# A change to a kernel

A Trainium2 kernel in raw Bass. Each change is traced through the code before it is run; then its result is given, and at the end why.

## The inputs

From the reference program:

~~~python
D_MODEL = 1024
BATCH = 1
SEQ = 512
DEPTH = 2
CHUNK = 64
N_MIXERS = 2
N_A_LAYERS = (DEPTH + 1) // 2
N_B_LAYERS = DEPTH // 2
SGU_CHUNK = 2 * CHUNK
SGU_HALF = D_MODEL
SGU_GROUPS = 16
SGU_GROUP_DIM = SGU_HALF // SGU_GROUPS
RWKV_HEAD_DIM = 64
RWKV_HEADS = D_MODEL // RWKV_HEAD_DIM
DECAY_LORA = 64
AAA_LORA = 64
GATE_LORA = 160
GN_EPS = 64e-5
N_SHIFT_MIX = 6
FFN_DIM = 2816
CONV_WIDTH = 3
RMS_EPS = 1e-6
GRID_W = 64
NORM_EPS = 1e-6
NA_HEADS = 8
NA_HEAD_DIM = 64
NA_WIDTH = NA_HEADS * NA_HEAD_DIM
NA_KH_MAX = 8
NA_KW = 16
SSD_D_INNER = D_MODEL
SSD_HEAD_DIM = 64
SSD_HEADS = SSD_D_INNER // SSD_HEAD_DIM
SSD_GROUPS = 4
SSD_STATE = 128
SSD_CONV = 4
SSD_CHUNK = 128
SSD_CONV_DIM = SSD_D_INNER + 2 * SSD_GROUPS * SSD_STATE
DT_MIN = 0.001
DT_MAX = 0.1
EVEN_SPLITS = [NA_WIDTH, 2 * NA_WIDTH, 3 * NA_WIDTH,
               3 * NA_WIDTH + SSD_D_INNER,
               3 * NA_WIDTH + SSD_D_INNER + SSD_CONV_DIM]
EVEN_MIX_WIDTH = NA_WIDTH + SSD_D_INNER
def setup_inputs(seed=0):
    out = dict(first_inputs(seed))
    for name, value in second_inputs(seed + 1).items():
        if name != "x":
            out[name + "_2"] = value
    return out
def setup_inputs(seed=0):
    import zlib
    import numpy as np
    out = dict(_drawn_inputs(seed))
    spreads = {}
    factors = {'sgu_g_v': 3.076,
     'rwkv_w1': 8.0,
     'rwkv_w2': 8.0,
     'rwkv_a1': 8.0,
     'rwkv_a2': 8.0,
     'rwkv_ln_b': 4.823,
     'na_q_norm_2': 8.0,
     'na_k_norm_2': 8.0,
     'na_rel_bias_2': 8.0,
     'ssd_conv_b_2': 5.096,
     'ssd_D_2': 7.26,
     'ssd_out_norm_2': 3.558,
     'odd_mix_norm_2': 8.0,
     'gqa_q_norm_2': 8.0,
     'gqa_k_norm_2': 8.0,
     'ffn_norm_2': 3.324}
    for name, (base, spread) in spreads.items():
        noise = np.random.default_rng([zlib.crc32(name.encode()), seed]).standard_normal(out[name].shape)
        drawn = base * np.exp(spread * noise) if base else spread * noise
        out[name] = __import__('jax').numpy.asarray(drawn.astype(out[name].dtype))
    for name, factor in factors.items():
        out[name] = (out[name] * factor).astype(out[name].dtype)
    return out
~~~

## The kernel

This version passes the check below. Parts that the changes do not touch are left out, as marked.

~~~python
from contextlib import ExitStack, contextmanager
import numpy as np
import concourse.bass as bass
from concourse import mybir
F32 = mybir.dt.float32
F32R = mybir.dt.float32r
ACT = mybir.ActivationFunctionType
ALU = mybir.AluOpType
AX = mybir.AxisListType.X
P = 128
T = 512
D = 1024
KD = D // P
CH = 128
NCH = T // CH
FFN = 2816
KF = FFN // P
HD = 64
NH = 16
R = 4
# ... lines 21 to 31 left out
def places(parts):
    at, out = 0, {}
    for name, n in parts:
        out[name] = at
        at += n
    return out, at
CONST_AT, CONST_COLS = places(CONST_PARTS)
VECTOR_AT, VECTOR_COLS = places(VECTOR_PARTS)
def build(nc, dram, out):
    with ExitStack() as whole:
        def sbuf(name, shape):
            return whole.enter_context(nc.sbuf_tensor(name, shape, F32))
        def alias(name, at, shape):
            return nc.alloc_sbuf_tensor_at(name, shape, F32R, offset=at)
        arena_at = -(-nc.sbuf_base // 32) * 32
        arena = sbuf("arena", [P, 64, T])
# ... lines 48 to 53 left out
        spare = nc.alloc_sbuf_tensor_at("spare", [P, 4, T], F32, offset=high_at)
        const = sbuf("const", [P, CONST_COLS])
        vec = sbuf("vec", [P, VECTOR_COLS])
        work = sbuf("work", [P, 4, T])
        rows = sbuf("rows", [P, 4, T])
        roots = sbuf("roots", [P, NCH * NH])
        small = sbuf("small", [P, 192])
        psum = whole.enter_context(nc.psum_tensor("psum", [P, 8, T], F32))
        slot_filled = [whole.enter_context(nc.semaphore(f"slot_filled{r}")) for r in range(R)]
        unit_done = whole.enter_context(nc.semaphore("unit_done"))
        unit_high = whole.enter_context(nc.semaphore("unit_high"))
        unit_low = whole.enter_context(nc.semaphore("unit_low"))
        input_scaled, input_high, input_low = (whole.enter_context(nc.semaphore(f"input_{n}")) for n in ("scaled", "high", "low"))
        phases = [0]
        @contextmanager
        def phase(*names):
            sems = [nc.alloc_semaphore(f"{n}_{phases[0]}") for n in names]
            phases[0] += 1
            with nc.Block() as block:
                yield block, *sems
            for s in sems:
                nc.gpsimd.sem_clear(s)
                nc.release_semaphore(s)
        seen = {}
        def rounded(start, n=8):
            if (start, n) not in seen:
                seen[start, n] = alias(f"rounded_{start}_{n}", arena_at + start * T * 4, [P, n, T])
            return seen[start, n]
        def two_parts(high_at, low_at, n=8):
            return lambda k: (rounded(high_at, n)[:, k, :], rounded(low_at, n)[:, k, :])
        def con(name, width=P, off=0, rows_=P):
            a = CONST_AT[name] + off
            return const[0:rows_, a:a + width]
        def col(name, i=0, n=1, rows_=slice(0, P)):
# ... lines 88 to 95 left out
        def flat(x):
            return x.rearrange("p a t -> p (a t)")
        def span(i, n):
            return flat(arena[:, i:i + n, :])
        ORDER = ["sgu_in", "sgu_out", "up0", "down0", "rwkv_r", "rwkv_k", "rwkv_v", "rwkv_o", "up1", "down1",
# ... lines 101 to 106 left out
        class Stream:
# ... lines 108 to 115 left out
            def place(self, r):
                m, part = divmod(r, len(self.parts))
                k0, nk = self.parts[part]
                return m, k0, nk, part == len(self.parts) - 1
# ... lines 120 to 129 left out
        def load_unit(sp, st, g, r):
            m, k0, nk, _ = st.place(r)
# ... lines 132 to 136 left out
        def load_stream(sp, name):
# ... lines 138 to 145 left out
            at = ORDER.index(name) + 1
            if at < len(ORDER):
                for r in range(R):
                    sp.wait_ge(unit_done, st.first + st.units - R + r + 1)
                    load_unit(sp, Stream(ORDER[at]), 0, r)
        class Inputs:
# ... lines 152 to 159 left out
            def high(self, act):
                for i in range(self.n):
                    if self.gain:
                        act.wait_ge(input_scaled, self.scaled_before + i + 1)
                    nc.scalar.activation(self.parts(i)[0], self.whole_tile(i), ACT.Copy).then_inc(input_high, 1)
# ... lines 165 to 181 left out
        def products(pe, name, rhs, taken, inputs=None):
            st = Stream(name)
            def body(g):
                for r in range(st.body):
                    m, k0, nk, last = st.place(r)
# ... lines 187 to 189 left out
                    for k in range(nk):
# ... lines 191 to 193 left out
                        blk = slice(k * P, (k + 1) * P)
# ... lines 195 to 199 left out
                        mm = nc.tensor.matmul(psum[:, m, :], ring_low[:, r % R, blk], x_high,
                                              start=False, stop=end)
                    mm.then_inc(unit_done, 1)
            loop(pe, st.groups, body)
        def split_high(act, st, g, r):
            nk = st.place(r % st.body)[2]
# ... lines 206 to 209 left out
            nc.scalar.activation(high_r[:, r % HIGHS, 0:nk * P], ring[:, r % R, 0:nk * P], ACT.Copy).then_inc(unit_high, 1)
# ... lines 211 to 278 left out
        def split_tiles(n, src, parts):
            with phase("high_done", "low_done") as (block, high_done, low_done):
                @block.scalar
                def _(act):
                    for i in range(n):
                        nc.scalar.activation(parts(i)[0], src(i), ACT.Copy).then_inc(high_done, 1)
# ... lines 285 to 290 left out
        def norm(src, dst, n, gather, spread, gain, scale, guard, guard_op, parts=None, squares_ready=False):
            with phase("squared", "summed", "guarded", "rooted", "inverted", "spread_done", "scaled", "high_done",
# ... lines 293 to 298 left out
                def _(act):
# ... lines 300 to 305 left out
                    for i in range(n if parts and not leave else 0):
                        act.wait_ge(scaled, i + 1)
                        nc.scalar.activation(parts(i)[0], rows[:, 2 + i % 2, :], ACT.Copy).then_inc(high_done, 1)
# ... lines 309 to 449 left out
        def swiglu(layer):
            inputs = ffn_input(lambda i: col("ffn2_g", layer * KD + i))
            name = f"up{layer + 2}"
            with phase("gated", "multiplied", "taken", "hidden_high", "hidden_low") as \
# ... lines 454 to 465 left out
                def _(act):
                    def read(g, r, done):
# ... lines 468 to 471 left out
                        else:
                            nc.scalar.activation(work[:, r // 2, :], psum[:, r, :], ACT.Copy).then_inc(taken, 2)
# ... lines 474 to 497 left out
        def sgu():
# ... lines 499 to 502 left out
            with phase("taken", "ws_loaded", "masked") as (block, taken, ws_loaded, masked):
# ... lines 504 to 511 left out
                def _(dve):
                    split_and_read(dve, "sgu_in", split_low, inputs=inputs)
                    dve.wait_ge(ws_loaded, 16)
                    nc.vector.tensor_tensor(wcv, wcv, con("le").unsqueeze(1).to_broadcast([P, NH, P]),
                                            ALU.mult).then_inc(masked, 1)
# ... lines 517 to 547 left out
        def rwkv():
            XN, XX, MX, RR, KK, VV, WW, AA = (8 * i for i in range(8))
# ... lines 550 to 556 left out
            with phase("loaded", "shifted") as (block, loaded, shifted):
                @block.sync
                def _(sp):
                    sp.dma_start(span(RR, 5)[:, 0:8 * 288], dram["lora1"]).then_inc(loaded, 16)
# ... lines 561 to 581 left out
            with phase("mixed", "mix_used", "kept", "cleared", "first_mixed", "mixed_high", "mixed_low") as \
                    (block, mixed, mix_used, kept, cleared, first_mixed, mixed_high, mixed_low):
                @block.vector
                def _(dve):
                    for n, (which, _) in enumerate(LOW_RANK):
                        for i in range(KD):
# ... lines 588 to 590 left out
                            if n == 0:
                                mix(0, i, AA).then_inc(first_mixed, 1)
                @block.tensor
                def _(pe):
                    for n, (which, parts) in enumerate(LOW_RANK):
                        for k in range(KD):
                            pe.wait_ge(mixed, n * KD + k + 1)
                            for at, m, row, _ in parts:
                                mm = nc.tensor.matmul(psum[0:m, row, :], lw1[:, k, at:at + m], arena[:, MX + k, :],
                                                      start=(k == 0), stop=(k == KD - 1))
                            mm.then_inc(mix_used, 1)
# ... lines 602 to 608 left out
                def _(pool):
                    nc.gpsimd.memset(rows[HD:P, 0:2, :], 0.0).then_inc(cleared, 1)
                    pool.wait_ge(cleared, 1)
                    part(pool, VV, AA, first_mixed, mixed_high, mixed_low)
            for name, dst, high, low, ahead in (("rwkv_r", RR, VV, AA, (2, WW, MX)), ("rwkv_k", KK, WW, MX, (3, XN, AA)),
                                                ("rwkv_v", VV, XN, AA, None)):
                with phase("mixed", "mixed_high", "mixed_low", "taken") as (block, mixed, mixed_high, mixed_low, taken):
# ... lines 616 to 619 left out
                    def _(dve):
                        def mix_ahead(g, m, done):
                            which, _, to = ahead
                            mix(which, g * R + m, to).then_inc(mixed, 1)
# ... lines 624 to 628 left out
                    def _(act):
                        def read(g, m, done):
                            done()
                            nc.scalar.activation(tile_of(arena, g * R + (m + dst)), psum[:, m, :], ACT.Copy).then_inc(taken, 1)
# ... lines 633 to 638 left out
            with phase("loaded_w", "loaded_a", "cleared", "summed", "kept") as (block, loaded_w, loaded_a, cleared, summed, kept):
                @block.vector
                def _(dve):
                    for w in (w2, a2):
                        nc.vector.memset(w[HD:P, :], 0.0).then_inc(cleared, 1)
# ... lines 644 to 647 left out
                jobs = [(w2, 0, WW, "w0", m) for m in range(KD)] + [(a2, 1, AA, "a0", m) for m in range(KD)]
                @block.tensor
                def _(pe):
                    for n, (w, row, dst, bias, m) in enumerate(jobs):
                        if m == 0:
                            pe.wait_ge(loaded_a if n else loaded_w, 16)
                            pe.wait_ge(cleared, 2 if n else 1)
# ... lines 655 to 659 left out
                def _(act):
                    for n, (w, row, dst, bias, m) in enumerate(jobs):
# ... lines 662 to 664 left out
            with phase("scaled") as (block, scaled):
                @block.vector
                def _(dve):
                    for i in range(KD):
                        nc.vector.tensor_scalar(arena[:, XN + i, :], arena[:, KK + i, :], col("k_k", i), None,
# ... lines 670 to 677 left out
            with phase("tmp_done", "k_done", "rk_done", "bonus_scaled", "summed", "scanned", "mid_done", "centred", "less") as \
                    (block, tmp_done, k_done, rk_done, bonus_scaled, summed, scanned, mid_done, centred, less):
                @block.vector
                def _(dve):
                    for i in range(KD):
                        if i >= 4:
                            dve.wait_ge(k_done, i - 3)
                        nc.vector.tensor_scalar(work[:, i % 4, :], arena[:, AA + i, :], -1.0, col("k_a", i),
                                                ALU.add, ALU.mult).then_inc(tmp_done, 1)
                        for c in range(NCH):
                            s = slice(c * CH, (c + 1) * CH)
                            nc.vector.tensor_tensor_scan(arena[:, XX + i, s], con("ones"), arena[:, WW + i, s], 0.0,
                                                         ALU.mult, ALU.add).then_inc(scanned, 1)
                        dve.wait_ge(tmp_done, i + 1)
                        nc.vector.scalar_tensor_tensor(out=arena[:, KK + i, :], in0=work[:, i % 4, :], scalar=1.0,
                                                       in1=arena[:, KK + i, :], op0=ALU.add, op1=ALU.mult).then_inc(k_done, 1)
# ... lines 694 to 697 left out
                    nc.vector.tensor_tensor(sums, sums, small[:, 0:32].unsqueeze(2).to_broadcast([P, 32, CH]),
                                            ALU.subtract).then_inc(centred, 1)
                    dve.wait_ge(centred, 1)
                    nc.vector.tensor_tensor(whole_of(WW), whole_of(XX), whole_of(WW), ALU.subtract).then_inc(less, 1)
# ... lines 702 to 704 left out
                def _(pool):
                    for i in range(KD):
                        m = arena[:, MX + i, :]
                        pool.wait_ge(k_done, i + 1)
                        nc.gpsimd.tensor_tensor(m, arena[:, RR + i, :], arena[:, KK + i, :], ALU.mult).then_inc(rk_done, 1)
                @block.scalar
                def _(act):
                    for i in range(KD):
                        act.wait_ge(rk_done, i + 1)
                        nc.scalar.activation(arena[:, MX + i, :], arena[:, MX + i, :], ACT.Copy, scale=col("r_k", i)).then_inc(bonus_scaled, 1)
                @block.tensor
                def _(pe):
                    pe.wait_ge(bonus_scaled, KD)
                    for c in range(NCH):
                        for i in range(KD):
                            mm = nc.tensor.matmul(psum[:, 0, c * NH + 2 * i:c * NH + 2 * i + 2],
                                                  arena[:, MX + i, c * CH:(c + 1) * CH], con("halves", 2),
                                                  start=True, stop=True)
                    mm.then_inc(summed, 1)
            with phase("b_done", "e1", "e2", "e3", "mids", "hats", "ends", "bonus_kept") as \
                    (block, b_done, e1, e2, e3, mids, hats, ends, bonus_kept):
                @block.scalar
                def _(act):
# ... lines 728 to 730 left out
                    nc.scalar.activation(whole_of(WW), whole_of(WW), ACT.Exp, scale=-EXP_HALF).then_inc(e3, 1)
                    nc.scalar.activation(small[:, 96:128], small[:, 0:32], ACT.Exp, scale=-EXP_HALF).then_inc(mids, 1)
                @block.gpsimd
                def _(pool):
                    nc.gpsimd.tensor_tensor(whole_of(AA), whole_of(XN), whole_of(AA), ALU.mult).then_inc(b_done, 1)
                @block.vector
                def _(dve):
                    dve.wait_ge(e1, 1)
                    nc.vector.tensor_tensor(whole_of(RR), whole_of(RR), whole_of(MX), ALU.mult).then_inc(hats, 1)
# ... lines 740 to 742 left out
                    nc.vector.tensor_tensor(whole_of(KK), whole_of(KK), whole_of(XX), ALU.mult).then_inc(hats, 1)
                    dve.wait_ge(e3, 1)
                    nc.vector.scalar_tensor_tensor(out=whole_of(WW), in0=whole_of(WW), scalar=-1.0, in1=whole_of(XN),
                                                   op0=ALU.mult, op1=ALU.mult).then_inc(hats, 1)
                    dve.wait_ge(b_done, 1)
                    nc.vector.tensor_tensor(whole_of(AA), whole_of(AA), whole_of(XX), ALU.mult).then_inc(hats, 1)
# ... lines 749 to 755 left out
            yt = whole_of(VV).rearrange("p (c f) -> p c f", c=NCH)
            bufs = []
            for s in (XN, XX):
                w = whole_of(s)
                bufs.append(dict(
                    m=w[:, 0:2048].rearrange("p (k h t) -> p k h t", k=4, h=4),
                    x=w[:, 2048:3072].rearrange("p (k h t) -> p k h t", k=2, h=4),
                    xf=w[:, 2048:3072], lb=w[:, 3072:3584].rearrange("p (h t) -> p h t", h=4),
                    t1=w[:, 3584:4096].rearrange("p (h t) -> p h t", h=4), t1f=w[:, 3584:4096]))
            wf = flat(work[:, :, :])
            bk, z, sa = wf[:, 0:512], wf[:, 512:768], wf[:, 768:1024]
            padded = flat(spare[:, 0:2, :]).rearrange("p (w i e t) -> p w i e t", w=2, i=2, e=2)
            state = flat(spare[:, 2:4, :]).rearrange("p (i f) -> p i f", i=KD)
            AB, RB, AK, RK = range(4)
            KINDS = (AB, 4, RB, AK, RK)
            LEVELS, UNITS, LAST = 6, 4 * NCH, 4 * (NCH - 1)
            def per_head(ap):
                return ap.unsqueeze(1).to_broadcast([P, 4, P])
            def place(u):
                return u // 4, slice(u // 4 * CH, (u // 4 + 1) * CH), 2 * (u % 4)
            with phase("cleared", "padded_done", "scored", "masked", "first_inv", "ones_added", "lb_ready", "t1_done", "t1_kept",
                       "p_done", "pt_done", "x_added", "xt_added", "bk_turned", "bk_kept", "z_done", "z_kept", "sa_done",
                       "sa_kept", "y_done", "y_kept", "s_done", "s_added", "s_kept") as \
                    (block, cleared, padded_done, scored, masked, first_inv, ones_added, lb_ready, t1_done, t1_kept,
                     p_done, pt_done, x_added, xt_added, bk_turned, bk_kept, z_done, z_kept, sa_done,
                     sa_kept, y_done, y_kept, s_done, s_added, s_kept):
                @block.tensor
                def _(pe):
                    def score(u, n):
                        c, cs, i0 = place(u)
                        kind, job = KINDS[n], 5 * u + n
                        if n == 0:
                            pe.wait_ge(padded_done, 4 * (u + 1))
                        if job >= 2:
                            pe.wait_ge(masked, job - 1)
                        for j in range(4):
                            mine = padded[:, 1 if kind in (AK, RK) else 0, j // 2, j % 2, :]
                            other = arena[:, (RR if kind in (RB, RK) else WW) + i0 + j // 2, cs]
                            lhs, rhs = (other, mine) if kind == 4 else (mine, other)
                            mm = nc.tensor.matmul(psum[:, 3 + job % 2, j * P:(j + 1) * P], lhs, rhs, start=True, stop=True)
                        mm.then_inc(scored, 1)
                    def corrections_in(u):
                        c, cs, i0 = place(u)
                        if 0 < u <= LAST:
                            pe.wait_ge(s_kept, 2 * u)
                        if c < NCH - 1:
                            for w, slot in enumerate((AA, KK)):
                                for i in range(2):
                                    tr = nc.tensor.transpose(psum[:, 5, (2 * w + i) * P:(2 * w + i + 1) * P],
                                                             arena[:, slot + i0 + i, cs], con("ident"))
                            tr.then_inc(bk_turned, 1)
                        pe.wait_ge(masked, 5 * u + 5)
                        if c:
                            pe.wait_ge(s_kept, 2 * (u - 3))
                        for j in range(4):
                            if c and j % 2 == 0:
                                nc.tensor.matmul(psum[:, 6, j * HD:(j + 2) * HD], arena[:, WW + i0 + j // 2, cs],
                                                 state[:, i0 + j // 2, :], start=True, stop=False)
                            mm = nc.tensor.matmul(psum[:, 6, j * HD:(j + 1) * HD], bufs[u % 2]["m"][:, AK, j, :],
                                                  values(u, j), start=(c == 0), stop=(c == 0 or j % 2 == 1))
                        mm.then_inc(z_done, 1)
# ... lines 817 to 819 left out
                    def corrections(u):
                        pe.wait_ge(z_kept, u + 1)
                        pe.wait_ge(xt_added, LEVELS * (u + 1))
                        for j in range(4):
                            mm = nc.tensor.matmul(psum[:, 6, 4 * HD + j * HD:4 * HD + (j + 1) * HD],
                                                  bufs[u % 2]["x"][:, 1, j, :], z[:, j * HD:(j + 1) * HD], start=True, stop=True)
                        mm.then_inc(sa_done, 1)
                    def output(u):
                        c, cs, i0 = place(u)
# ... lines 829 to 831 left out
                        for j in range(4):
                            if c and j % 2 == 0:
                                nc.tensor.matmul(psum[:, 7, j * HD:(j + 2) * HD], arena[:, RR + i0 + j // 2, cs],
                                                 state[:, i0 + j // 2, :], start=True, stop=False)
                            o = psum[:, 7, j * HD:(j + 1) * HD]
                            nc.tensor.matmul(o, bufs[u % 2]["m"][:, RB, j, :], sa[:, j * HD:(j + 1) * HD], start=(c == 0), stop=False)
                            mm = nc.tensor.matmul(o, bufs[u % 2]["m"][:, RK, j, :], values(u, j), start=False,
                                                  stop=(c == 0 or j % 2 == 1))
                        mm.then_inc(y_done, 1)
                    def change(u):
                        if u >= LAST:
                            return
                        pe.wait_ge(bk_kept, u + 1)
                        for i in range(2):
                            o = psum[:, 5, i * P:(i + 1) * P]
                            nc.tensor.matmul(o, bk[:, i * P:(i + 1) * P], sa[:, i * P:(i + 1) * P], start=True, stop=False)
                            mm = nc.tensor.matmul(o, bk[:, (2 + i) * P:(3 + i) * P], values(u, 2 * i, 2), start=False, stop=True)
                        mm.then_inc(s_done, 1)
                    def fill(u, l, late):
                        if u and l < 3:
                            step = {(0, 0): corrections_in, (1, 0): corrections, (2, 0): output, (2, 1): change}.get((l, late))
                            if step:
                                step(u - 1)
                        if u + 1 < UNITS and 3 <= l and not (l == 5 and late):
                            score(u + 1, 2 * (l - 3) + late)
                    for n in range(5):
                        score(0, n)
                    for u in range(UNITS):
                        x = bufs[u % 2]["x"]
                        for l in range(LEVELS):
                            pe.wait_ge(lb_ready, LEVELS * u + l + 1)
                            if l == 0:
                                pe.wait_ge(ones_added, u + 1)
                            else:
                                pe.wait_ge(x_added, 5 * u + l)
                            for j in range(4):
                                mm = nc.tensor.matmul(psum[:, 0, j * P:(j + 1) * P], bufs[u % 2]["lb"][:, j, :],
                                                      x[:, 0, j, :], start=True, stop=True)
                            mm.then_inc(t1_done, 1)
                            fill(u, l, 0)
                            pe.wait_ge(t1_kept, LEVELS * u + l + 1)
                            if u or l:
                                pe.wait_ge(xt_added, LEVELS * u + l)
                            for which in ((1, 2) if l < 5 else (2,)):
                                for j in range(4):
                                    t1, xt = bufs[u % 2]["t1"][:, j, :], x[:, 1, j, :]
                                    lhs, rhs = (xt, t1) if which == 1 else (t1, xt)
                                    mm = nc.tensor.matmul(psum[:, which, j * P:(j + 1) * P], lhs, rhs, start=True, stop=True)
                                mm.then_inc(p_done if which == 1 else pt_done, 1)
                            fill(u, l, 1)
                    for step in (corrections_in, corrections, output):
                        step(UNITS - 1)
                @block.scalar
                def _(act):
                    def pad(u, e):
                        c, cs, i0 = place(u)
                        if u:
                            act.wait_ge(scored, 5 * u)
                        ps = slice(e * HD, (e + 1) * HD)
                        for w, slot in enumerate((AA, KK)):
                            nc.scalar.activation(padded[ps, w, :, e, :], arena[ps, slot + i0:slot + i0 + 2, cs],
                                                 ACT.Copy).then_inc(padded_done, 1)
                    act.wait_ge(cleared, 1)
                    pad(0, 0)
                    pad(0, 1)
                    for u in range(UNITS):
                        for l in range(LEVELS):
                            act.wait_ge(t1_done, LEVELS * u + l + 1)
                            nc.scalar.activation(bufs[u % 2]["t1f"], psum[:, 0, :], ACT.Copy).then_inc(t1_kept, 1)
                            if l == 0 and 0 < u <= LAST:
                                act.wait_ge(bk_turned, u)
                                nc.scalar.activation(bk, psum[:, 5, :], ACT.Copy).then_inc(bk_kept, 1)
                            if l in (1, 2) and u + 1 < UNITS:
                                pad(u + 1, l - 1)
                @block.vector
                def _(dve):
                    def mask(u, n):
                        kind, job = KINDS[n], 5 * u + n
                        if n == 0 and u >= 2:
                            dve.wait_ge(y_done, u - 1)
                        dve.wait_ge(scored, job + 1)
                        by = con("pair_low") if kind == 4 else con("lt") if kind in (AB, AK) else con("le")
                        to = bufs[u % 2]["x"][:, 0] if kind == 4 else bufs[u % 2]["m"][:, kind]
                        nc.vector.tensor_tensor(to, psum[:, 3 + job % 2, :].rearrange("p (h t) -> p h t", h=4), per_head(by),
                                                ALU.mult).then_inc(masked, 1)
                    def keep_z(u):
                        dve.wait_ge(z_done, u + 1)
                        nc.vector.tensor_copy(z, psum[:, 6, 0:4 * HD]).then_inc(z_kept, 1)
                    def keep_sa(u):
                        dve.wait_ge(sa_done, u + 1)
                        nc.vector.tensor_copy(sa, psum[:, 6, 4 * HD:8 * HD]).then_inc(sa_kept, 1)
                    def keep_y(u):
                        dve.wait_ge(y_done, u + 1)
                        q = u % 4
                        nc.vector.tensor_copy(yt[:, u // 4, q * 4 * HD:(q + 1) * 4 * HD], psum[:, 7, 0:4 * HD]).then_inc(y_kept, 1)
                    def keep_state(u):
                        if u >= LAST:
                            return
                        c, cs, i0 = place(u)
                        dve.wait_ge(s_done, u + 1)
                        dve.wait_ge(y_done, u + 1)
                        for e in range(2):
                            ps, f = slice(e * HD, (e + 1) * HD), slice(e * HD, (e + 1) * HD)
                            s0 = state[ps, i0:i0 + 2, f]
                            new = psum[ps, 5, 0:2 * P].rearrange("p (i f) -> p i f", i=2)[:, :, f]
                            sc = scl[ps, i0:i0 + 2, c:c + 1].to_broadcast([HD, 2, HD])
# ... lines 938 to 943 left out
                    def fill(u, l, late):
                        if u and l < 3:
                            step = {(0, 0): keep_z, (1, 0): keep_sa, (2, 0): keep_y, (2, 1): keep_state}.get((l, late))
                            if step:
                                step(u - 1)
                        if u + 1 < UNITS and 3 <= l and not (l == 5 and late):
                            mask(u + 1, 2 * (l - 3) + late)
                    for n in range(5):
                        mask(0, n)
                    for u in range(UNITS):
# ... lines 954 to 962 left out
                    for step in (keep_z, keep_sa, keep_y):
                        step(UNITS - 1)
                @block.gpsimd
                def _(pool):
                    def first_blocks(u):
                        b = bufs[u % 2]
                        pool.wait_ge(masked, 5 * u + 1)
                        nc.gpsimd.tensor_tensor(b["x"][:, 1], b["m"][:, AB], per_head(con("levels")), ALU.mult).then_inc(first_inv, 1)
                        pool.wait_ge(first_inv, u + 1)
                        pool.wait_ge(masked, 5 * u + 2)
                        x8 = b["xf"].rearrange("p (h t) -> p h t", h=8)
                        nc.gpsimd.tensor_tensor(x8, x8, con("ident").unsqueeze(1).to_broadcast([P, 8, P]),
                                                ALU.add).then_inc(ones_added, 1)
                    nc.gpsimd.memset(flat(spare[:, :, :]), 0.0).then_inc(cleared, 1)
                    first_blocks(0)
                    for u in range(UNITS):
                        b = bufs[u % 2]
                        for l in range(LEVELS):
                            if l:
                                pool.wait_ge(t1_done, LEVELS * u + l)
                            nc.gpsimd.tensor_tensor(b["lb"], b["m"][:, AB], per_head(con("levels", P, (l + 1) * P)),
                                                    ALU.mult).then_inc(lb_ready, 1)
                        if u + 1 < UNITS:
# ... lines 986 to 989 left out
            with phase("g2_loaded", "mean_sum", "mean_done", "less_mean", "squared", "var_sum", "var_done", "rooted",
# ... lines 991 to 999 left out
                def _(dve):
# ... lines 1001 to 1004 left out
                    nc.vector.tensor_tensor(yw, yw, m2.unsqueeze(2).to_broadcast([P, 64, HD]), ALU.subtract).then_inc(less_mean, 1)
# ... lines 1006 to 1012 left out
                    nc.vector.tensor_tensor(yw, yw, m1.unsqueeze(2).to_broadcast([P, 64, HD]), ALU.mult).then_inc(done, 1)
                @block.gpsimd
                def _(pool):
                    vw = whole_of(MX).rearrange("p (j f) -> p j f", f=HD)
                    nc.gpsimd.tensor_tensor(vw, vw, small[:, 128:192].unsqueeze(2).to_broadcast([P, 64, HD]), ALU.mult).then_inc(done, 1)
# ... lines 1018 to 1023 left out
            def take(eng, j, bank):
                i = j // 2
                if j % 2 == 0:
                    return nc.scalar.activation(arena[:, RR + i, :], bank, ACT.Identity, bias=col("ln_b", i), scale=col("ln_w", i))
                return nc.vector.tensor_copy(arena[:, KK + i, :], bank)
            transposes(2 * KD, lambda j, b: (yt, vt)[j % 2][:, b, (j // 2) * P:(j // 2 + 1) * P], take)
            with phase("summed", "gated", "added") as (block, summed, gated, added):
# ... lines 1031 to 1039 left out
                def _(dve):
                    for m in range(KD):
                        y = arena[:, RR + m, :]
                        nc.vector.tensor_tensor(y, y, arena[:, KK + m, :], ALU.add).then_inc(added, 1)
# ... lines 1044 to 1046 left out
            parts = two_parts(WW, RR)
            add_projection("rwkv_o", parts, Inputs(KD, lambda i: arena[:, RR + i, :], parts))
        def attention(units, sb, pr, pt, bias, before):
# ... lines 1050 to 1052 left out
            with phase("scored", "biased", "maxed", "negated", "expd", "turned", "pt_kept", "pv_done", "inverted",
# ... lines 1054 to 1059 left out
                def _(pe):
                    for i in range(n + 3):
                        if i < n:
                            if i >= 4:
                                pe.wait_ge(biased if bias else expd, i - 3)
                            nc.tensor.matmul(psum[:, i % 4, :], units[i][0], units[i][1], start=True, stop=True).then_inc(scored, 1)
# ... lines 1066 to 1074 left out
                        if i >= 3:
# ... lines 1076 to 1079 left out
                            for b in range(4):
                                mm = nc.tensor.matmul(psum[:, 6 + u % 2, 0:HD], pt[u % 2][:, b * P:(b + 1) * P],
                                                      units[u][2](b), start=(b == 0), stop=(b == 3))
                            mm.then_inc(pv_done, 1)
                @block.scalar
                def _(act):
                    for i in range(n + 1):
# ... lines 1087 to 1096 left out
                        if i >= 1:
# ... lines 1098 to 1101 left out
                            nc.scalar.activation(pt[u % 2], psum[:, 4 + u % 2, :], ACT.Copy).then_inc(pt_kept, 1)
                @block.vector
                def _(dve):
                    def maximum(i):
                        dve.wait_ge(scored, i + 1)
# ... lines 1107 to 1137 left out
        def key_halves(keys, first):
            with phase("zeroed", "copied") as (block, zeroed, copied):
# ... lines 1140 to 1144 left out
                def _(dve):
                    for n, (e, t) in enumerate(keys):
                        ps = slice(e * HD, (e + 1) * HD)
                        nc.vector.tensor_copy(arena[ps, first + n, :], arena[ps, t, :]).then_inc(copied, 1)
        def even_in():
            XN, Q, Z, XS = 0, 8, 20, 28
# ... lines 1151 to 1158 left out
            with phase("taken", "biased", "tap0", "tap1", "tap3", "wdt_loaded", "dt_done", "dt_kept") as \
# ... lines 1160 to 1165 left out
                def _(pe):
                    products(pe, name, two_parts(XN, XNL), taken, inputs)
                    pe.wait_ge(wdt_loaded, 16)
                    for c in range(NCH):
                        for k in range(2 * KD):
                            x = two_parts(XN, XNL)(k % KD)[k // KD]
                            mm = nc.tensor.matmul(psum[:, 4, c * 32:(c + 1) * 32], x[:, c * CH:(c + 1) * CH].bitcast(F32),
                                                  wdt[:, k % KD, :], start=(k == 0), stop=(k == 2 * KD - 1))
                    mm.then_inc(dt_done, 1)
                @block.scalar
                def _(act):
                    def read_copy(g, r, done):
                        done()
                        nc.scalar.activation(tile_of(arena, g * R + (r + Q)), psum[:, r, :], ACT.Copy).then_inc(taken, 1)
# ... lines 1180 to 1207 left out
            U, DT, AC, TM = (rows[:, 3, 128 * a:128 * (a + 1)] for a in range(4))
# ... lines 1209 to 1233 left out
            with phase("summed", "totalled", "kept", "doubled", "turned", "picked", "zeroed", "high_done", "low_done", "rest",
# ... lines 1235 to 1238 left out
                def _(pe):
                    for c in range(NCH):
                        for back in range(2):
                            d = slice(c * 32 + back * 16, c * 32 + back * 16 + 16)
                            mm = nc.tensor.matmul(psum[:, 0, d], con("ge") if back else con("le"), U[:, d], start=True, stop=True)
                    mm.then_inc(summed, 1)
# ... lines 1245 to 1264 left out
                def _(act):
                    nc.scalar.activation(SUM_PARTS[64:P], vec[64:P, 0:T], ACT.Copy, scale=0.0).then_inc(zeroed, 1)
                    act.wait_ge(turned, 1)
                    nc.scalar.activation(SUM_PARTS[0:64], psum[0:64, 1, :], ACT.Copy).then_inc(high_done, 1)
# ... lines 1269 to 1273 left out
        def ssd():
            XN, Z, XS, BT, CT, XT = 0, 20, 28, 36, 40, 44
# ... lines 1276 to 1283 left out
            def masked(grp, back):
# ... lines 1285 to 1296 left out
            UNITS = 32
            with phase("spread_done", "argued", "argued_back", "expd", "weighted", "dtx_done", "source_done", "inside_done", "y_kept",
# ... lines 1299 to 1304 left out
                def _(pe):
# ... lines 1306 to 1311 left out
                    def products_bc(grp):
                        if grp:
                            pe.wait_ge(state_kept, 2 * grp)
                        for i in range(NCH):
                            s = slice(i * P, (i + 1) * P)
                            mm = nc.tensor.matmul(psum[:, 4, s], arena[:, BT + grp, s], arena[:, CT + grp, s], start=True, stop=True)
                        mm.then_inc(bc_done, 1)
# ... lines 1319 to 1322 left out
                    def inside(u):
# ... lines 1324 to 1328 left out
                        for i in range(NCH):
                            mm = nc.tensor.matmul(psum[:, 2 + h % 2, i * HD:(i + 1) * HD], work[:, u % 4, i * P:(i + 1) * P],
                                                  dtx(u)[:, i, :], start=(back == 0 and i == 0), stop=(back == 1 and i == NCH - 1))
                        mm.then_inc(inside_done, 1)
                    def states(grp):
# ... lines 1334 to 1336 left out
                        for k in range(3):
                            if k == 2:
                                pe.wait_ge(first_kept, grp + 1)
                            for back, x in ((0, xt), (1, yt)):
                                i = 3 - k if back else k
                                mm = nc.tensor.matmul(psum[:, 4 + k % 2, back * GW:(back + 1) * GW], b_tokens[:, i * P:(i + 1) * P],
                                                      x[:, i, grp * GW:(grp + 1) * GW], start=True, stop=True)
                            mm.then_inc(state_done, 1)
                    def bring(n):
# ... lines 1346 to 1349 left out
                        for back in range(*directions(j)):
                            mm = nc.tensor.matmul(psum[:, 6 + n % 2, back * GW:(back + 1) * GW], arena[:, CT + grp, j * P:(j + 1) * P],
                                                  state_after[2 - j if back else j - 1][:, back * GW:(back + 1) * GW],
                                                  start=True, stop=True)
                        mm.then_inc(brought, 1)
# ... lines 1355 to 1435 left out
                def _(act):
                    def keep_b(grp):
# ... lines 1438 to 1440 left out
                        nc.scalar.activation(b_tokens, psum[:, 5, :], ACT.Copy).then_inc(b_kept, 1)
                    def keep(h):
                        act.wait_ge(inside_done, 2 * h + 2)
                        act.wait_ge(state_done, 3 * (h // 4 + 1))
                        nc.scalar.activation(yt[:, :, h * HD:(h + 1) * HD], psum[:, 2 + h % 2, 0:4 * HD]
                                             .rearrange("p (c f) -> p c f", c=NCH), ACT.Copy).then_inc(y_kept, 1)
# ... lines 1447 to 1559 left out
        def gqa():
            XN, Q, K, V, COS, SIN, VT, OT = 0, 8, 16, 18, 20, 21, 22, 24
# ... lines 1562 to 1747 left out
~~~

## The check

Each version is built for the chip and then run in the instruction-level simulator with its race detector on. The run must end, and the outputs must be finite and agree with the reference within bounds. A version can fail by a data race, a semaphore race, a deadlock, NaN or inf, wrong values, a read of memory that it has not written, or a refusal by the build. The simulator fills memory that was never written with NaN and refuses most reads of bytes that still belong to an earlier tile. The race detector takes semaphore waits and drains, with what follows from them, as order. Queue order serves between TensorE's matmuls and transposes, except in the row-tile case below; on another engine it does not order a compute instruction's write after an earlier compute instruction's read, whatever the distance. It also counts as data races, when nothing orders them, two engines on one PSUM bank and 32-partition quadrant, reads included; two matmuls from different row tiles of one tiling mode into one bank and quadrant; and two Pool instructions in which different Q7 cores both read or both write the same 16 partitions, the cores being counted from each operand's start partition. A wait on an engine's compute instruction covers its earlier compute instructions. Most reads of SBUF or PSUM bytes last written under another tensor's name are refused, padding included.

## Change 1, to the kernel above

~~~diff
--- before.py
+++ after.py
@@ -69,7 +69,7 @@
         def phase(*names):
             sems = [nc.alloc_semaphore(f"{n}_{phases[0]}") for n in names]
             phases[0] += 1
-            with nc.Block() as block:
+            with nc.Block(no_gpsimd_drain=True) as block:
                 yield block, *sems
             for s in sems:
                 nc.gpsimd.sem_clear(s)
~~~

### Trace

1. The diff has one hunk. In `phase`, `with nc.Block() as block:` becomes `with nc.Block(no_gpsimd_drain=True) as block:`. It touches the end of every block opened through `phase`. No buffer, bank, shape, index or printed semaphore count changes. After the block, `nc.gpsimd.sem_clear(s)` and `nc.release_semaphore(s)` stay.

2. What could depend on a Pool drain? Among other things, bytes that Pool reads or writes in one phase and another engine touches in the next, and semaphores that Pool increments and that `nc.gpsimd.sem_clear(s)` then clears. Pool work that another engine awaits inside the same block does not depend on it.

3. Work awaited inside the block. In the k_a phase, Pool writes MX tiles with `.then_inc(rk_done, 1)`. ACT waits `rk_done` at 1, then 5 in the middle, then 8 at i = 7, so all eight writes are covered. In the exp phase, Pool's single write of AA incs `b_done`, and DVE runs `dve.wait_ge(b_done, 1)` before multiplying AA. Both are closed by waits.

4. The scan phase. The Pool memset of `spare` incs `cleared`, and ACT runs `act.wait_ge(cleared, 1)` before `pad(0, 0)`. For `lb_ready`, PE waits LEVELS * u + l + 1: 1 at u = 0, l = 0, then 48 at u = 7, l = 5, and 96 at u = 15, l = 5. Pool makes 16 * 6 = 96 increments. `ones_added` is waited up to 16. Pool's final multiplication is thus awaited by PE itself.

5. Work that crosses the edge. In the low-rank phase Pool runs `part(pool, VV, AA, first_mixed, mixed_high, mixed_low)`, and the first trip of the next loop is `("rwkv_r", RR, VV, AA, ...)`, whose products take VV and AA as high and low. The semaphores `mixed_high` and `mixed_low` belong to the earlier phase. The PE lines printed there wait on `mixed` only, so no printed wait orders Pool's last tile before PE's reads in the next phase. The body of `part` is left out.

6. Similarly, in the group-norm phase Pool rewrites `vw`, a view of MX, with `.then_inc(done, 1)`. The following `transposes` call reads `yt` and `vt`. The binding of `vt` and any wait on `done` are left out. These handovers rest on the block's end.

7. Does the block's end still order them? The option removes Pool's separate drain, but nothing in its name removes the meeting of the engines. All engines must still leave one block before the next starts, and Pool takes part in that with a signal that the others wait for. The all-engine barrier is described as drain plus wait across five engines, so the signal comes from a draining meeting. The check also says that a wait on an engine's compute instruction covers its earlier compute instructions; likewise, if the signal comes from a drain, a wait on Pool's signal takes in the `part` writes and the MX multiplication.

8. A caution to step 7: the Trainium skill's PSUM page states that an increment on a trailing nop is not a completion signal, while one on a drain is. Were the meeting a bare sequencer signal, step 5 would be a data race on AA between Pool and PE. The printed lines do not expand the block's end, so this remains the open risk.

9. Semaphore clears. `nc.gpsimd.sem_clear(s)` runs on Pool after the block. Waits by other engines on `s` stand before those engines' signals, and those engines keep their drains, so their increments are complete. Pool's own increments, for example on `mixed_low`, stand before Pool's meeting signal, so the same ordering covers them.

10. DMA. The loads printed with a phase semaphore go through `sp.dma_start`, for example span(RR, 5) with `loaded`, so their descriptors come from the hardware path. The skill's DMA page ties software descriptor generation to GpSimd-issued transfers, and no printed line issues one from Pool. A drain of that path has nothing printed to wait for.

11. Pool against Pool across blocks. The memset of `rows[HD:P, 0:2, :]` starts at partition 64 and is followed by `pool.wait_ge(cleared, 1)`, inside its own block. That wait closes this pair of differing core ranges.

12. Weighing. No cycle, capacity or value changes. The riskiest access is PE's read of VV and AA in `rwkv_r` after Pool's `part`; what closes it is the engine meeting at the end of the `with nc.Block(...)` body, whose wait covers Pool's earlier instructions. A data race there is the alternative if that meeting does not count as completion. The forecast is a pass, with moderate confidence.

Verdict before the run: it passes the check (chance of passing: 60 in 100).

### Result

The version failed with a data race.

~~~text
RaceCondition: Single-core race (core 0)
READ(work) without proper synchronization with prior op WRITE(work) which is Pool instruction #20, but this READ is only synchronized with Pool instructions through #19.
Prior Instruction I-1169 :  PL TensorTensor wait:S[squares_summed_7]>=6 out=[dt.float32@work_set+1024:[[2048, 128], [1, 512]]] in=[dt.float32@work_set+1024:[[2048, 128], [1, 512]], dt.float32@work_set+512:[[2048, 128], [1, 512]]] op=AluOpType.add  update:S[squares_summed_7]++1
Current Instruction I-1516 :  PE Matmult out=[dt.float32@psum_set+2048:[[4096, 128], [1, 512]]] in=[dt.float32@work_set+1024:[[2048, 128], [1, 512]], dt.float32@const_set+1536:[[3430, 128], [1, 128]]] start_tensor_calc=True stop_tensor_calc=True tile_size=(128, 128) tile_position=(0, 0)  update:S[summed_8]++1
~~~

## Why change 1 failed

Another version passed the same check. Against the failing version (the hunks that bear on the fault; 5 others are left out):

~~~diff
--- before.py
+++ after.py
@@ -69,7 +69,7 @@
         def phase(*names):
             sems = [nc.alloc_semaphore(f"{n}_{phases[0]}") for n in names]
             phases[0] += 1
-            with nc.Block(no_gpsimd_drain=True) as block:
+            with nc.Block() as block:
                 yield block, *sems
             for s in sems:
                 nc.gpsimd.sem_clear(s)
~~~

The change opens every phase with `nc.Block(no_gpsimd_drain=True)`. In the message, Pool's I-1169 adds two `work` tiles in place and increments `squares_summed_7`. PE's I-1516 then reads the same bytes, `work_set+1024`, with update `summed_8`. The suffix is `phases[0]`, so the two instructions sit in phases 7 and 8; the add is phase 7's and the matmul the next phase's. The Pool add itself waits `squares_summed_7>=6`. No wait on its own increment reaches PE, so only the block's end could order it.

The deciding rule comes from the check and the message: waits and drains count as order. The message says PE is synchronized with Pool "only ... through #19" while the write is #20. Pool's meeting signal at the block's end, with no drain before it, therefore does not cover Pool's last instruction.

Hunk 1 of the repair restores `with nc.Block() as block:`, whose drain orders that write before the next block. This cures the fault; the other edits have no part in it.

On a chip the hazard is likely real: the PSUM page says a sequencer increment may fire while engine work is in flight, and a drain or an engine-attached increment signals completion. Whether stale bytes would actually be read was not run.

The trace in hindsight. Step 7 went wrong: "the signal comes from a draining meeting" and a wait on Pool's signal "takes in the `part` writes". It took the meeting to drain every engine, although the flag `no_gpsimd_drain=True` names a Pool drain that is removed, and the run shows that the meeting that remains does not cover Pool's last write. Step 12 repeats the error: it says that the meeting's wait covers Pool's earlier instructions, and it rests the pass on that. Step 8 had the right rule for this write, that an increment on a trailing nop, without a drain, is no completion signal, and named the resulting Pool-to-PE race, but left it as an "open risk". The flag's name and that rule were enough to tip the forecast.

Step 9 rests on the same false ordering for Pool's own increments; the message does not report a clear race, so that part is not run. Step 10 looked only at DMA descriptors, whereas the drain matters for compute writes. Steps 5 and 6 found the right kind of handover but not the pair reported. No step visited `norm`, whose parameter `squares_ready` hints that squares come from an earlier phase; its body is left out. The passing version restores the drain, so the suspected handovers of steps 5 and 6 are ordered there by it.

To carry over. When a change removes an engine's drain at the end of a block, look for that engine's last write in one block that another engine reads in the next with no semaphore wait on that write. A meeting signal issued with neither a drain nor the engine's own wait on its last instruction does not show that this instruction has completed.
